# A change to a kernel

A Trainium2 kernel in raw Bass. Each change is traced through the code before it is run; then its result is given, and at the end why.

## The inputs

From the reference program:

~~~python
D_MODEL = 1024
BATCH = 1
SEQ = 2048
DEPTH = 1
DEC_BATCH = 1
DEC_SEQ = 32
PAST_LEN = 256
CHUNK = 64
N_META = 16
META_PAD = (-N_META) % CHUNK
HEAD_DIM = 64
A_HEADS = D_MODEL // 128
A_KV_HEADS = A_HEADS // 4
A_GROUP = A_HEADS // A_KV_HEADS
WINDOW = 128
WIN_CHUNKS = WINDOW // CHUNK
B_HEADS = D_MODEL // 256
SB_BLOCK = 128
C_HEADS = D_MODEL // 256
C_DK = HEAD_DIM
C_DV = HEAD_DIM
CONV_W = 4
GDN_CHUNK = 64
D_A = A_HEADS * HEAD_DIM
D_KV_A = A_KV_HEADS * HEAD_DIM
D_B = B_HEADS * HEAD_DIM
D_C = C_HEADS * C_DV
D_MIX = D_A + D_B + D_C
C_CONV = C_HEADS * (2 * C_DK + C_DV)
N_IN = D_A + 2 * D_KV_A + 3 * D_B + C_CONV + 2 * C_HEADS + D_MIX
RMS_EPS = 1e-6
NEG = -1e30
kernel_name = "hybrid_stream_swa_sb_gdn_step"
_drawn_inputs = setup_inputs
def setup_inputs(seed: int = 0) -> dict:
    key = jax.random.key(seed)
    ks = jax.random.split(key, 20)
    f32 = jnp.float32
    win_rows = min(WINDOW, PAST_LEN)
    nrm = lambda k, shape, scale: scale * jax.random.normal(k, shape, f32)
    dt = jnp.exp(jax.random.uniform(ks[15], (DEPTH, C_HEADS), f32, math.log(1e-3), math.log(1e-1)))
    return {
        'x_prompt': nrm(ks[0], (BATCH, SEQ, D_MODEL), 1.0),
        'x_sample': nrm(ks[1], (DEC_BATCH, DEC_SEQ, D_MODEL), 1.0),
        'cache_a_k': nrm(ks[2], (DEPTH, DEC_BATCH, win_rows, A_KV_HEADS, HEAD_DIM), 1.0),
        'cache_a_v': nrm(ks[3], (DEPTH, DEC_BATCH, win_rows, A_KV_HEADS, HEAD_DIM), 1.0),
        'cache_b_k': nrm(ks[4], (DEPTH, DEC_BATCH, PAST_LEN, B_HEADS, HEAD_DIM), 1.0),
        'cache_b_v': nrm(ks[5], (DEPTH, DEC_BATCH, PAST_LEN, B_HEADS, HEAD_DIM), 1.0),
        'state_c_conv': nrm(ks[6], (DEPTH, DEC_BATCH, CONV_W - 1, C_CONV), 1.0),
        'state_c_ssm': nrm(ks[7], (DEPTH, DEC_BATCH, C_HEADS, C_DK, C_DV), 0.1),
        'meta_tokens': nrm(ks[8], (N_META, D_MODEL), 1.0),
        'norm_pre': 1.0 + nrm(ks[9], (DEPTH, D_MODEL), 0.02),
        'norm_post': 1.0 + nrm(ks[10], (DEPTH, D_MODEL), 0.02),
        'w_in': nrm(ks[11], (DEPTH, D_MODEL, N_IN), D_MODEL ** -0.5),
        'w_out': nrm(ks[12], (DEPTH, D_MIX, D_MODEL), D_MIX ** -0.5),
        'sinks_a': nrm(ks[13], (DEPTH, A_HEADS), 0.5),
        'conv_c': nrm(ks[14], (DEPTH, CONV_W, C_CONV), CONV_W ** -0.5),
        'a_log_c': jnp.log(jax.random.uniform(ks[16], (DEPTH, C_HEADS), f32, 1.0, 16.0)),
        'dt_bias_c': dt + jnp.log(-jnp.expm1(-dt)),
        'onorm_c': 1.0 + nrm(ks[17], (DEPTH, C_DV), 0.02),
    }
def setup_inputs(seed=0):
    import zlib
    import numpy as np
    out = dict(_drawn_inputs(seed))
    spreads = {}
    factors = {}
    for name, (base, spread) in spreads.items():
        noise = np.random.default_rng([zlib.crc32(name.encode()), seed]).standard_normal(out[name].shape)
        drawn = base * np.exp(spread * noise) if base else spread * noise
        out[name] = __import__('jax').numpy.asarray(drawn.astype(out[name].dtype))
    for name, factor in factors.items():
        out[name] = (out[name] * factor).astype(out[name].dtype)
    return out
~~~

## The kernel

This version passes the check below. Parts that the changes do not touch are left out, as marked.

~~~python
from contextlib import ExitStack
import numpy as np
import concourse.bass as bass
from concourse import mybir
F32 = mybir.dt.float32
F32R = mybir.dt.float32r
BF16 = mybir.dt.bfloat16
ALU = mybir.AluOpType
ACT = mybir.ActivationFunctionType
AX = mybir.AxisListType
P = 128
D = 1024
KT = D // P
SEQ, NMETA, NSAMP, PAST, WIN = 2048, 16, 32, 256, 128
CH = 64
# ... lines 16 to 18 left out
SROW = ROW0 + SEQ
TILES = -(-(SROW + NSAMP) // P)
T = TILES * P
LAST = TILES - 1
SP0 = SROW - LAST * P
AH, AKV, BH, CHD = 8, 2, 4, 4
AG = AH // AKV
QA, KA, VA, QB, KB, VB, XC = 0, 512, 640, 768, 1024, 1280, 1536
AB, ZZ = 2304, 2312
VAW, VBW, ABW = 128, 256, 8
RV = VAW + VBW + ABW
SCALE = HD ** -0.5
NEG = -1e30
# ... lines 32 to 38 stand in the diff
NB = len(CBLOCKS)
SBLOCKS = [(max(PAD, CW * b), min(CW * (b + 1), SROW + NSAMP) - max(PAD, CW * b)) for b in range(NB)]
RAWZ = KT
LEVELS = 6
C_ID, C_TRI, C_BLK, C_LO, C_HI = 0, 128, 256, 384, 512
# ... lines 44 to 76 left out
def stream_layer(nc, io):
    top = ExitStack()
    with top:
# ... lines 80 to 84 left out
        def sb(name, shape, dt=F32, st=top):
            return st.enter_context(nc.sbuf_tensor(fresh(name), shape, dt))
        def pb(name, shape, st):
            return st.enter_context(nc.psum_tensor(fresh(name), shape, F32))
        def sem(name, st):
            return nc.alloc_semaphore(name=fresh(name))
# ... lines 91 to 93 left out
        base_flat = base[:, :, :].rearrange("p k t -> p (k t)")
        w_raw = base_flat[:, 0:KT * D].rearrange("p (k n) -> p k n", k=KT)
        mixers = top.enter_context(ExitStack())
# ... lines 97 to 101 left out
        mix, uT, sz, hs, cv = io["mix"], io["uT"], io["sz"], io["hs"], io["cv"]
        ident = cf[:, C_ID:C_ID + P]
# ... lines 104 to 112 left out
        def rows_and_conv(cx, acc, side, begun):
# ... lines 114 to 118 left out
            AT = SROW - CBLOCKS[NB - 1][0]
# ... lines 120 to 124 left out
            with ExitStack() as st:
# ... lines 126 to 189 left out
                with nc.Block() as block:
                    @block.sync
                    def _(sp):
# ... lines 193 to 215 left out
                        def store_split(n):
                            s, part = in_block(n)
# ... lines 218 to 221 left out
                        def store_conv(b, c):
                            c0, w = CBLOCKS[b]
# ... lines 224 to 337 left out
                    def _(act):
# ... lines 339 to 346 left out
                        def split_high(n):
                            b, (s, part) = n // BT, in_block(n)
                            act.wait_ge(kept, 2 * n + 2)
                            if b >= 2:
                                act.wait_ge(acc_ready, NC * (b - 1))
                                act.wait_ge(split_out[n % (2 * BT)], 32 * (n // (2 * BT)))
                            act.activation(h_hi[:, s, :, part], hf, ACT.Copy).then_inc(high, 1)
# ... lines 354 to 409 left out
                        def gate_sums():
# ... lines 411 to 413 left out
                            for c in range(2):
                                for par in range(2):
                                    half = slice(par * CH, par * CH + CH)
# ... lines 417 to 460 left out
                    def _(dve):
# ... lines 462 to 471 left out
                        def split_low(n):
                            s, part = in_block(n)
                            dve.wait_ge(high, n + 1)
                            dve.tensor_tensor(h_lo[:, s, :, part], hf, h_hi[:, s, :, part].bitcast(F32), ALU.subtract).then_inc(low, 1)
# ... lines 476 to 498 left out
                        def sample_rows():
                            ys = y[(NB - 1) % 2][:, :, AT:AT + NSAMP]
                            part = y[(NB - 1) % 2][:, :, AT + NSAMP:AT + 2 * NSAMP]
# ... lines 502 to 597 left out
                    def _(pe):
                        def turn(n):
                            pe.wait_ge(scaled, n + 1)
                            for half in range(2):
                                if n:
                                    pe.wait_ge(kept, 2 * n - 1 + half)
                                for k in range(KT // 2):
                                    at = (half * KT // 2 + k) * P
# ... lines 606 to 673 left out
        class SideProjection:
            def __init__(self, st, acc, tiles, sizes):
# ... lines 676 to 683 left out
                loads, last_use, recent, first = [0, 0], {}, (NB - 2) % 2, 0
# ... lines 685 to 715 left out
            def products(self, pe, first, count):
                for p in range(first, min(first + count, self.pieces)):
                    n, k = divmod(p, KT)
                    t, b, step = self.order[n]
                    z, width = self.step_slot[step], SBLOCKS[b][1]
# ... lines 721 to 733 left out
            def split_high(self, act, t):
                act.wait_ge(self.w_in_slot[t % 2], 32 * (t // 2 + 1))
                act.activation(self.w[:, self.slot[t], 0], self.raw[:, t % 2], ACT.Copy).then_inc(self.w_high, 1)
            def split_low(self, dve, t):
                dve.wait_ge(self.w_high, t + 1)
                w = self.w[:, self.slot[t]]
                dve.tensor_tensor(w[:, 1], self.raw[:, t % 2], w[:, 0].bitcast(F32), ALU.subtract).then_inc(self.w_low, 1)
            def keep(self, act, n):
                width = SBLOCKS[self.order[n][1]][1]
# ... lines 743 to 748 left out
            def load_rows(self, pool, done):
# ... lines 750 to 753 left out
                c0, width = SBLOCKS[self.order[self.step_end[step] - 1][1]]
# ... lines 755 to 757 left out
            def load(self, sp, t):
                if t >= len(self.tiles):
                    return
                at, segs = 0, self.tiles[t][0]
# ... lines 762 to 766 left out
            def store(self, sp, n):
                t, b, _ = self.order[n]
                c0, width = SBLOCKS[b]
# ... lines 770 to 782 left out
        def delta_net(cx, side, begun):
            with ExitStack() as st:
# ... lines 785 to 791 left out
                tg, dec, at, xt0, xc, rr, vn, oo, osq = (carve(4, CH) for _ in range(9))
# ... lines 793 to 799 left out
                prev_in, diff_done, first_zero, first_in = (sem(n, st) for n in ("prev_in", "diff_done", "first_zero", "first_in"))
# ... lines 801 to 823 left out
                part = lambda b: slice(b * CH, (b + 1) * CH)
                cols = lambda m: slice(m * P, (m + 1) * P)
                NL = LEVELS - 1
# ... lines 827 to 837 left out
                with nc.Block() as block:
# ... lines 839 to 901 left out
                    def _(pe):
# ... lines 903 to 944 left out
                        def level_x(m, l):
                            pe.wait_ge(xh_kept, NL * m + l)
                            pe.wait_ge(y_kept, NL * m + l)
                            for a in range(2):
                                for c in range(2):
                                    for b in range(2):
                                        turned, y = xh[part(b), a, c], yh[part(b), c, a]
                                        k_, m_ = (turned, y) if l < NL else (y, turned)
                                        last = pe.matmul(b_x[part(c), b, a], k_, m_, start=True, stop=True)
                            last.then_inc(z_ready, 1)
                        def read_state(c):
                            m, at0 = c // 2, (c % 2) * CH
# ... lines 957 to 962 left out
                            for h in range(4):
                                half = slice((h % 2) * CH, (h % 2) * CH + CH)
# ... lines 965 to 969 left out
                        def new_values(c):
                            m, at0 = c // 2, (c % 2) * CH
# ... lines 972 to 977 left out
                            half = slice(at0, at0 + CH)
# ... lines 979 to 981 left out
                        def update_state(c):
                            m, at0 = c // 2, (c % 2) * CH
                            half = slice(at0, at0 + CH)
# ... lines 985 to 990 left out
                        def outputs(c):
                            m, half = c // 2, part(c % 2)
# ... lines 993 to 1103 left out
                    def _(dve):
# ... lines 1105 to 1146 left out
                        def residual(c):
                            m, at0 = c // 2, (c % 2) * CH
                            half = slice(at0, at0 + CH)
# ... lines 1150 to 1157 left out
                        def values(c):
                            m, at0 = c // 2, (c % 2) * CH
                            half = slice(at0, at0 + CH)
# ... lines 1161 to 1171 left out
                        def finish(m):
# ... lines 1173 to 1179 left out
                            dve.tensor_tensor(oo[:, :, :], oo[:, :, :], b_vn[:, 1], ALU.add).then_inc(o_sum, 1)
# ... lines 1181 to 1183 left out
                            dve.tensor_reduce(oss[:, :], osq[:, :, :], AX.X, ALU.add).then_inc(o_rss, 1)
# ... lines 1185 to 1224 left out
        def a_key_stores(m):
            pk = io["p_a_k"][0, 0].rearrange("t h d -> t (h d)")
            sk = io["s_a_k"][0, 0].rearrange("t h d -> t (h d)")
            if m == LAST - 1:
                return [(pk[0:WIN - SP0, :], slice(SP0, P))]
            return [(pk[WIN - SP0:WIN, :], slice(0, SP0)), (sk[WIN - NSAMP:WIN, :], slice(SP0, SP0 + NSAMP))]
        def b_key_stores(m):
            pk = io["p_b_k"][0, 0].rearrange("t h d -> t (h d)")
            sk = io["s_b_k"][0, 0].rearrange("t h d -> t (h d)")
            if m == 0:
                return [(pk[0:P - PAD, :], slice(PAD, P))]
            if m == LAST:
                return [(pk[m * P - PAD:m * P - PAD + SP0, :], slice(0, SP0)), (sk, slice(SP0, SP0 + NSAMP))]
# ... lines 1238 to 1243 stand in the diff
                nsink, psink = (sb(n, [P, 2, AG], st=st) for n in ("nsink", "psink"))
                krow = sb("krow", [P, 2, P], st=st)
                pr = sb("pr", [P, 4, AG, 2 * P], st=st)
                pt = sb("pt", [P, 2, 2, AG, P], st=st)
                mx, nm, den, se, rd = (sb(n, [P, 4, AG], st=st) for n in ("mx", "nm", "den", "se", "rd"))
                b_sc = pb("b_sc", [P, 2, AG, 2 * P], st)
                b_pt = pb("b_pt", [P, 2, AG, P], st)
# ... lines 1251 to 1261 stand in the diff
                units = [(m, s) for m in range(TILES + 1) for s in range(AG // 2)]
                slots = [(j, u) for u in range(2) for j in range(AKV)]
                N = len(units)
                def keys(m):
                    return P if m == 0 else (WIN + NSAMP if m == TILES else 2 * P)
                def rows_of(m):
                    return NSAMP if m == TILES else P
                def key_tiles(m, j):
                    d = slice(j * HD, (j + 1) * HD)
                    if m == 0:
                        return [(vA[:, 0, d], slice(0, P), 0)]
                    if m == TILES:
                        new = slice(SP0, SP0 + NSAMP)
                        return [(vc[:, d], slice(0, P), 0), (vA[new, LAST, d], new, WIN)]
                    return [(vA[:, m - 1, d], slice(0, P), 0), (vA[:, m, d], slice(0, P), P)]
                with nc.Block() as block:
                    @block.sync
                    def _(sp):
                        def load_piece(i):
                            rows = slice(PIECES[i] * P if i else 0, PIECES[i + 1] * P)
                            sp.dma_start(reg[:, 0:5, rows], uT[0:5, :, rows].rearrange("k p t -> p k t")).then_inc(u_in[i], 16)
                        load_piece(0)
                        sp.dma_start(kc[:, :], io["cache_a_k"][0, 0].rearrange("t h d -> t (h d)")).then_inc(cache_in, 16)
# ... lines 1285 to 1303 stand in the diff
                            m, s = units[n]
                            R, K = rows_of(m), keys(m)
                            if n >= 2:
                                pe.wait_ge(exp_done, AG * (n - 1))
                            if s == 0 and m in PIECES[:-1]:
                                pe.wait_ge(u_in[PIECES.index(m)], 16)
                            half = [slice(j * CH, (j + 1) * CH) for j in range(AKV)]
                            q0 = SROW if m == TILES else m * P
                            for a in range(0, AG, 2):
                                if m < TILES:
                                    at = M_A0 if m == 0 else (M_A1 if m == 1 else M_A)
                                    pe.matmul(b_sc[:, n % 2, a:a + 2, 0:K], identb, wide(cb[:, at:at + K], 2), start=True, stop=False,
                                              skip_group_check=True)
                            for j, u in slots:
                                rows = u_first if m == 0 else reg
                                qh, at = rows[half[j], 2 * s + u, q0:q0 + R], 2 * j + u
                                if m < TILES:
                                    k0 = max(m - 1, 0) * P
                                    last = pe.matmul(b_sc[0:R, n % 2, at, 0:K], qh, rows[half[j], 4, k0:k0 + K], start=False, stop=True,
                                                     skip_group_check=True)
# ... lines 1324 to 1327 left out
                        def turn(n):
                            m, s = units[n]
                            R = rows_of(m)
# ... lines 1331 to 1339 left out
                        def values(n):
                            m, s = units[n]
                            R = rows_of(m)
                            pe.wait_ge(pt_kept_act, n + 1)
                            pe.wait_ge(pt_kept_dve, n + 1)
                            if n >= 4 and s == 0:
                                pe.wait_ge(o_kept, n // 2 - 1)
                            heads = [key_tiles(m, j) for j in range(AKV)]
                            for t in range(len(heads[0])):
                                for j in range(AKV):
                                    v, part, _ = heads[j][t]
                                    last = pe.matmul(b_o[j * CH:(j + 1) * CH, m % 2, 2 * s:2 * s + 2, 0:R], v, pt[part, n % 2, t, 2 * j:2 * j + 2, 0:R],
                                                     start=(t == 0), stop=(t == len(heads[0]) - 1))
                            last.then_inc(o_ready, 1)
                        for n in range(N + 4):
                            if n < N:
                                scores(n)
                            if n == 2:
                                pe.wait_ge(cache_in, 32)
                                pe.transpose(b_pt[:, 0, 0, :], kc[:, :], ident).then_inc(turned, 1)
# ... lines 1360 to 1367 left out
                        last.then_inc(krow_turned, 1)
                    @block.scalar
                    def _(act):
                        def exps(n):
                            m, s = units[n]
                            R, K = rows_of(m), keys(m)
# ... lines 1374 to 1380 left out
                            act.activation(se[0:R, n % 4, :], se[0:R, n % 4, :], ACT.Exp).then_inc(sink_exp, 1)
                        def keep(n):
                            m, s = units[n]
                            R = rows_of(m)
                            act.wait_ge(pt_ready, n + 1)
# ... lines 1386 to 1399 stand in the diff
                            x = pr[0:R, n % 4, :, 0:K]
                            pool.tensor_tensor(x, x, rd[0:R, n % 4, :].unsqueeze(2).to_broadcast([R, AG, K]), ALU.mult).then_inc(normed, 1)
                    @block.vector
                    def _(dve):
# ... lines 1404 to 1409 left out
                        def bias(n):
                            m, s = units[n]
                            R, K = rows_of(m), keys(m)
# ... lines 1413 to 1420 left out
                            dve.tensor_tensor(se[0:R, n % 4, :], psink[0:R, s], nm[0:R, n % 4, :], ALU.add).then_inc(sink_biased, 1)
                        def norm(n):
                            m, s = units[n]
                            R, K = rows_of(m), keys(m)
                            dve.wait_ge(sink_exp, n + 1)
                            dve.wait_ge(exp_done, AG * (n + 1))
                            dve.tensor_tensor(den[0:R, n % 4, :], den[0:R, n % 4, :], se[0:R, n % 4, :], ALU.add).then_inc(den_ready, 1)
# ... lines 1428 to 1431 left out
                        def keep(n):
                            m, s = units[n]
                            R = rows_of(m)
                            dve.wait_ge(pt_ready, n + 1)
                            if n >= 2:
                                dve.wait_ge(o_ready, n - 1)
                            part = key_tiles(m, 0)[-1][1]
                            if m == 0:
                                dve.memset(pt[:, n % 2, 1, :, :], 0.0).then_inc(pt_kept_dve, 1)
                            else:
                                dve.tensor_copy(pt[part, n % 2, 1, :, 0:R], b_pt[0:part.stop - part.start, 1, :, 0:R]).then_inc(pt_kept_dve, 1)
                        def keep_out(m):
                            dve.wait_ge(o_ready, 2 * m + 2)
                            q0, cnt = (SROW, NSAMP) if m == TILES else (m * P, SP0 if m == LAST else P)
                            dve.tensor_copy(reg[:, 0:AG, q0:q0 + cnt], b_o[:, m % 2, :, 0:cnt]).then_inc(o_kept, 1)
                        for n in range(N + 5):
# ... lines 1448 to 1453 left out
                            if n == 2:
                                dve.wait_ge(turned, 1)
                                dve.tensor_copy(kcT[:, :], b_pt[:, 0, 0, :]).then_inc(kct_kept, 1)
                            if n >= 5 and n % 2 == 0:
                                keep_out((n - 5) // 2)
                        dve.wait_ge(krow_turned, 1)
                        dve.tensor_copy(krow[:, :, :], b_pt[:, 0, 0:2, :]).then_inc(krow_kept, 1)
        def stick_breaking():
# ... lines 1462 to 1468 stand in the diff
                kcT = sb("kcT", [P, 2, PAST], st=st)
                keepb = sb("keepb", [P, 2, 2, KC], st=st)
                vcprev = sb("vcprev", [P, 2, VBW], st=st)
                vends = sb("vends", [32, VBW], st=st)
# ... lines 1473 to 1490 stand in the diff
                    for a in range(2):
                        if m == TILES:
                            steps.append((m, a, 0, PAST + NSAMP, True, True))
                            continue
                        L = (m + 1) * P
                        for k0 in range((L - 1) // KC * KC, -1, -KC):
                            steps.append((m, a, k0, min(KC, L - k0), k0 + KC >= L, k0 == 0))
# ... lines 1498 to 1501 left out
                row_end = [s + 1 for s, s_ in enumerate(steps) if s_[5]]
                HALF_ROW = (T + 1) // 2
# ... lines 1504 to 1515 left out
                GROUPS = -(-TILES // 2)
                krow_turned, krow_kept, krow_out = sem("krow_turned", st), sem("krow_kept", st), [sem(f"krow_out{i}", st) for i in range(2)]
                assert GROUPS <= TAIL
                def key_group(g):
                    return range(2 * g, min(2 * g + 2, TILES))
# ... lines 1521 to 1524 left out
                def key_tiles(s, hh):
                    m, a, k0, nk = steps[s][:4]
# ... lines 1527 to 1532 left out
                def keep_weights(eng, s, hh, copy):
                    eng.wait_ge(wt_ready, 2 * s + hh + 1)
                    if s >= 2:
                        eng.wait_ge(o_ready, s - 1)
                    R = rows_of(steps[s][0])
                    tiles_ = key_tiles(s, hh)
                    full = [t for t, x in enumerate(tiles_) if x[1].stop - x[1].start == P]
                    first = copy(wt[:, s % 2, hh, 0:len(full), 0:R], b_w[:, hh, 0:len(full), 0:R])
                    if len(full) == len(tiles_):
                        first.then_inc(wt_kept[hh], 1)
                    else:
                        first.then_inc(part_kept, 1)
                        copy(wt[new, s % 2, hh, len(full), 0:R], b_w[0:NSAMP, hh, len(full), 0:R]).then_inc(wt_kept[hh], 1)
                with nc.Block() as block:
                    @block.sync
                    def _(sp):
# ... lines 1549 to 1551 left out
                        sp.wait_ge(ends_zero, 1)
                        sp.dma_start(vends[0:LAST, :], prompt[P - PAD - 1:LAST * P - PAD:P, :]).then_inc(ends_in, 16)
                        sp.dma_start(vends[TILES:TILES + 1, :], sample[NSAMP - 1:NSAMP, :]).then_inc(ends_in, 16)
                        sp.dma_start(vcprev[1:P, 0, :], old[0:P - 1, :]).then_inc(cache_in, 16)
                        sp.dma_start(vcprev[:, 1, :], old[P - 1:2 * P - 1, :]).then_inc(cache_in, 16)
# ... lines 1557 to 1574 stand in the diff
                            for dst, src in pieces[len(pieces) * g // GROUPS:len(pieces) * (g + 1) // GROUPS]:
                                sp.dma_start(dst, src).then_inc(wo_in, 16)
                        for i in range(2):
                            sp.wait_ge(krow_out[i], krow_transfers(i, GROUPS))
                        sp.wait_ge(wo_in, 16 * len(pieces))
                    @block.tensor
                    def _(pe):
# ... lines 1582 to 1607 stand in the diff
                                    last = pe.matmul(b_z[0:R, s % 2, hh, at:at + w], identb[0:R, 0:R], cb[0:R, mask:mask + w], start=False,
                                                     stop=(n == len(masks) - 1), skip_group_check=True)
                            last.then_inc(z_ready, 1)
                        def turn(s):
                            R, c0 = rows_of(steps[s][0]), row_base(s) + steps[s][2]
                            for hh in range(2):
                                pe.wait_ge(prod_ready, 2 * s + hh + 1)
                                if s >= 1:
                                    pe.wait_ge(wt_kept[hh], s)
                                for t, (_, part, at) in enumerate(key_tiles(s, hh)):
                                    kn = part.stop - part.start
                                    last = pe.transpose(b_w[0:kn, hh, t, 0:R], prod[0:R, hh, c0 + at:c0 + at + kn], ident[0:R, 0:R])
                                last.then_inc(wt_ready, 1)
                        def values(s):
                            m, a, k0, nk, first, last_ = steps[s]
                            R = rows_of(m)
                            pe.wait_ge(wt_kept0, s + 1)
                            pe.wait_ge(wt_kept1, s + 1)
                            if first and rowno[s] >= 1:
                                pe.wait_ge(o_kept, rowno[s])
                            if m == TILES:
                                pe.wait_ge(vc_done, 2)
                            heads = [key_tiles(s, hh) for hh in range(2)]
                            for t in range(len(heads[0])):
                                for hh in range(2):
                                    v, part, at = heads[hh][t]
                                    last = pe.matmul(b_o[hh * CH:hh * CH + CH, 0:R], v, wt[part, s % 2, hh, t, 0:R],
                                                     start=(first and t == 0), stop=(last_ and t == len(heads[0]) - 1))
                            last.then_inc(o_ready, 1)
                        def turn_keys(g):
                            if g:
# ... lines 1639 to 1648 stand in the diff
                                scores(s)
                            if s == 3:
                                pe.wait_ge(ends_in, 32)
                                for a in range(2):
                                    last = pe.transpose(b_k[:, a * (TILES + 1):(a + 1) * (TILES + 1)], vends[0:TILES + 1, a * P:(a + 1) * P],
                                                        ident[0:TILES + 1, 0:TILES + 1])
                                last.then_inc(vend_ready, 1)
                            if s == CACHE:
                                pe.wait_ge(vend_kept, 1)
                                pe.wait_ge(cache_in, 112)
                                for a in range(2):
                                    for t in range(2):
                                        last = pe.transpose(b_k[:, (2 * a + t) * P:(2 * a + t + 1) * P], kc[:, t, a * P:(a + 1) * P], ident)
# ... lines 1662 to 1670 left out
                    def _(act):
                        def sigmoids(s):
                            m, a, k0, nk, first, last_ = steps[s]
                            R = rows_of(m)
# ... lines 1675 to 1677 left out
                            act.activation(keepb[0:R, s % 2, :, 0:nk], b_z[0:R, s % 2, :, 0:nk], ACT.Sigmoid, scale=-SCALE).then_inc(keep_ready, 1)
                        def keep_keys(g):
                            act.wait_ge(krow_turned, g + 1)
                            if g >= 2:
                                act.wait_ge(krow_out[g % 2], krow_transfers(g % 2, g))
                            width = VBW * len(key_group(g))
                            act.activation(krow[:, g % 2, 0:width], b_k[:, 0:width], ACT.Copy).then_inc(krow_kept, 1)
                        for s in range(N + 2):
                            if s < N:
                                sigmoids(s)
                            if s >= 2:
                                for hh in range(2):
                                    keep_weights(act, s - 2, hh, lambda o, i: act.activation(o, i, ACT.Copy))
                            if s < N:
                                if 0 <= s - (N - TAIL) < GROUPS:
# ... lines 1693 to 1709 stand in the diff
                            m, a, k0, nk, first, last_ = steps[s]
                            R, c0 = rows_of(m), row_base(s) + k0
                            if prod_free[s]:
                                dve.wait_ge(wt_ready, 2 * prod_free[s])
                            if first:
                                dve.memset(prod[0:R, :, c0 + nk:c0 + nk + 1], 1.0).then_inc(one_ready, 1)
# ... lines 1716 to 1719 left out
                        def scan(s, hh):
                            m, a, k0, nk, first, last_ = steps[s]
                            R, c0 = rows_of(m), row_base(s) + k0
                            kv = keepb[0:R, s % 2, hh, 0:nk][:, ::-1]
                            dve.tensor_tensor_scan(prod[0:R, hh, c0:c0 + nk][:, ::-1], kv, kv, prod[0:R, hh, c0 + nk:c0 + nk + 1],
# ... lines 1725 to 1732 stand in the diff
                                dve.tensor_copy(vend[:, :, :], b_k[:, 0:2 * (TILES + 1)].rearrange("p (a m) -> p a m", a=2)).then_inc(vend_kept, 1)
                                dve.wait_ge(vend_kept, 1)
                            if s == CACHE + 1:
                                dve.wait_ge(turned, 1)
                                dve.tensor_copy(kcT[:, :, :], b_k[:, :].rearrange("p (a k) -> p a k", a=2)).then_inc(kct_kept, 1)
                                dve.wait_ge(first_zero, 1)
                                dve.wait_ge(cache_in, 112)
                                dve.tensor_tensor(vc[:, :, :], vcprev[:, :, :], vc[:, :, :], ALU.subtract).then_inc(vc_done, 1)
                                dve.tensor_tensor(dnew[new, :], dnew[new, :], vnew[new, :], ALU.subtract).then_inc(vc_done, 1)
                            if s >= 4 and steps[s - 4][5]:
                                dve.wait_ge(o_ready, s - 3)
# ... lines 1744 to 1748 left out
        def output():
            with ExitStack() as st:
# ... lines 1751 to 1758 left out
                mix_in, x_in, y_out = ([sem(f"{n}{i}", st) for i in range(3)] for n in ("mix_in", "x_in", "y_out"))
                names = "gpost_in w_hi w_lo z_sig z_gated gated m_hi m_lo y_ready sq_done ln_done rstd_done normed summed".split()
                (gpost_in, w_hi, w_lo, z_sig, z_gated, gated, m_hi, m_lo, y_ready, sq_done, ln_done, rstd_done, normed,
                 summed) = (sem(n, st) for n in names)
# ... lines 1763 to 1784 left out
                with nc.Block() as block:
                    @block.sync
                    def _(sp):
                        def load(n, s, q):
                            c = slice(n * P, (n + 1) * P) if exact(n) else bass.ds(n * P, P)
                            reuse(sp, m_lo, n)
                            sp.dma_start(mtile(s), mix[:, :, c].rearrange("k p t -> p k t")).then_inc(mix_in[s], 16)
# ... lines 1792 to 1857 left out
                    def _(dve):
# ... lines 1859 to 1874 left out
                        for k in range(KT):
                            dve.wait_ge(w_hi, k + 1)
                            dve.tensor_tensor(wlo[:, k, :], w_raw[:, k, :], whi[:, k, :].bitcast(F32), ALU.subtract).then_inc(w_lo, 1)
# ... lines 1878 to 1884 left out
                    def _(pool):
# ... lines 1886 to 1888 left out
                        def result(n, s, q):
                            part = slice(CH, P) if exact(n) and n == 0 else slice(0, SP0 + NSAMP if exact(n) and n == LAST else P)
# ... lines 1891 to 1894 left out
                            pool.tensor_tensor(yy[part, s], yy[part, s], xres[part, s, :], ALU.add).then_inc(summed, 1)
# ... lines 1896 to 1898 left out
                            elif exact(n) and n == LAST:
                                pool.dma_start(yp[SEQ - SP0:SEQ, :], yy[0:SP0, s]).then_inc(y_out[s], 16)
                                pool.dma_start(io["y_sample"][0], yy[SP0:SP0 + NSAMP, s]).then_inc(y_out[s], 16)
# ... lines 1902 to 1915 left out
        cx = {n: sb("cx_" + n, [P, TILES, 4], st=mixers) for n in ("g", "ngc", "beta", "eg", "neg_eg", "ekd")}
        cx["gl"] = sb("cx_gl", [P, TILES, 2, 2], st=mixers)
        cx["S"] = sb("cx_S", [P, 2, 2, HD], st=mixers)
        pair = lambda c0, g: [(c0 + g * HD, HD), (c0 + (AG + g) * HD, HD)]
        tile = lambda c0: [(c0, P)]
        qk_tiles = [pair(QA, g) for g in range(AG)] + [tile(c) for c in (KA, QB, QB + P, KB, KB + P)]
        z_tiles = [(segs, sz[n]) for n, segs in enumerate([pair(ZZ, g) for g in range(AG)] + [tile(ZZ + AH * HD + i * P) for i in range(4)])]
        fill = ExitStack()
        acc = pb("acc", [P, 2, 512], fill)
        side = SideProjection(fill, acc, [(segs, uT[n]) for n, segs in enumerate(qk_tiles)] + z_tiles, (6, 6, 5))
# ... lines 1926 to 1932 stand in the diff
        stage(output)
_INS = ["x_prompt", "x_sample", "cache_a_k", "cache_a_v", "cache_b_k", "cache_b_v", "state_c_conv", "state_c_ssm", "meta_tokens",
        "norm_pre", "norm_post", "w_in", "w_out", "sinks_a", "conv_c", "a_log_c", "dt_bias_c", "onorm_c"]
_OUTS = [("y_prompt", (1, SEQ, D)), ("y_sample", (1, NSAMP, D)),
# ... lines 1937 to 1940 left out
         ("s_b_k", (1, 1, NSAMP, BH, HD)), ("s_b_v", (1, 1, NSAMP, BH, HD)),
         ("s_c_conv", (1, 1, 3, 768)), ("s_c_ssm", (1, 1, CHD, HD, HD))]
def build(nc, arrays):
    io = {}
    for name, a in arrays.items():
        io[name] = nc.dram_tensor("in_" + name, a.shape, mybir.dt.from_np(a.dtype), kind="ExternalInput").ap()
    for name, shape in _OUTS:
        io[name] = nc.dram_tensor("out_" + name, shape, F32, kind="ExternalOutput").ap()
    for name, tiles in (("mix", KT), ("uT", 9), ("sz", KT), ("cv", 6)):
        io[name] = nc.dram_tensor(name + "_scratch", (tiles, P, T), F32, kind="Internal").ap()
    io["hs"] = nc.dram_tensor("hs_scratch", (2, KT, P, T), F32, kind="Internal").ap()
# ... lines 1952 to 1961 left out
~~~

## The check

Each version is built for the chip and then run in the instruction-level simulator with its race detector on. The run must end, and the outputs must be finite and agree with the reference within bounds. A version can fail by a data race, a semaphore race, a deadlock, NaN or inf, wrong values, a read of memory that it has not written, or a refusal by the build. The simulator fills memory that was never written with NaN and refuses most reads of bytes that still belong to an earlier tile. The race detector takes semaphore waits and drains, with what follows from them, as order. Queue order serves between TensorE's matmuls and transposes, except in the row-tile case below; on another engine it does not order a compute instruction's write after an earlier compute instruction's read, whatever the distance. It also counts as data races, when nothing orders them, two engines on one PSUM bank and 32-partition quadrant, reads included; two matmuls from different row tiles of one tiling mode into one bank and quadrant; and two Pool instructions in which different Q7 cores both read or both write the same 16 partitions, the cores being counted from each operand's start partition. A wait on an engine's compute instruction covers its earlier compute instructions. Most reads of SBUF or PSUM bytes last written under another tensor's name are refused, padding included.

## Change 1, to the kernel above

~~~diff
--- before.py
+++ after.py
@@ -32,7 +32,6 @@
 LN_EXP = "natural_log_exp_and_others"
 BLOCKS = [(512 * b, min(512, T - 512 * b)) for b in range(-(-T // 512))]
 NBLK = len(BLOCKS)
-SWAPPED = 3
 BT = 3
 CW = BT * P
 CBLOCKS = [(CW * b, min(CW, T - CW * b)) for b in range(-(-T // CW))]
@@ -1238,6 +1237,7 @@
             return [(pk[m * P - PAD:(m + 1) * P - PAD, :], slice(0, P))]
         def window_attention():
             with ExitStack() as st:
+                reg = sb("reg", [P, 5, T], st=st)
                 kc = sb("kc", [P, P], st=st)
                 vc = sb("vc", [P, P], st=st)
                 kcT = sb("kcT", [P, P], st=st)
@@ -1251,11 +1251,14 @@
                 b_o = pb("b_o", [P, 2, AG, P], st)
                 names = ("cache_in turned kct_kept nsink_ready scores_ready max_ready bias_ready exp_done sink_biased sink_exp "
                          "den_ready recip_ready normed pt_ready pt_kept_act pt_kept_dve o_ready o_kept "
-                         "swapped krow_turned krow_kept krow_out").split()
+                         "qk_high qk_low krow_turned krow_kept krow_out").split()
                 (cache_in, turned, kct_kept, nsink_ready, scores_ready, max_ready, bias_ready, exp_done, sink_biased, sink_exp,
                  den_ready, recip_ready, normed, pt_ready, pt_kept_act, pt_kept_dve, o_ready, o_kept,
-                 swapped, krow_turned, krow_kept, krow_out) = (sem(n, st) for n in names)
-                spilled = [sem(f"spilled{b}", st) for b in range(NBLK)]
+                 qk_high, qk_low, krow_turned, krow_kept, krow_out) = (sem(n, st) for n in names)
+                spilled = sem("spilled", st)
+                qk_in = [sem(f"qk_in{b}", st) for b in range(NBLK)]
+                qk_raw = qk_parts[:, 1].bitcast(F32)
+                SPLIT = 6
                 PIECES = [1, 2, 4, 8, 12, TILES]
                 u_in = [sem(f"u_in{i}", st) for i in range(len(PIECES) - 1)]
                 vA = vrow
@@ -1285,19 +1288,17 @@
                         sp.dma_start(vc[:, :], io["cache_a_v"][0, 0].rearrange("t h d -> t (h d)")).then_inc(cache_in, 16)
                         for i in range(1, len(PIECES) - 1):
                             load_piece(i)
-                        for b in range(SWAPPED):
-                            c0, w = BLOCKS[b]
-                            sp.wait_ge(o_kept, 4 * b + 5)
-                            sp.dma_start(mix[0:4, :, c0:c0 + w].rearrange("k p t -> p k t"), reg[:, 0:4, c0:c0 + w]).then_inc(spilled[b], 16)
-                            sp.dma_start(reg[:, 4:6, c0:c0 + w], uT[7:9, :, c0:c0 + w].rearrange("k p t -> p k t")).then_inc(swapped, 16)
-                            sp.wait_ge(spilled[b], 16)
-                            sp.dma_start(reg[:, 0:2, c0:c0 + w], uT[5:7, :, c0:c0 + w].rearrange("k p t -> p k t")).then_inc(swapped, 16)
-                        sp.wait_ge(swapped, 32 * SWAPPED)
+                        for b, (c0, w) in enumerate(BLOCKS):
+                            sp.dma_start(qk_raw[:, :, c0:c0 + w], uT[5:9, :, c0:c0 + w].rearrange("k p t -> p k t")).then_inc(qk_in[b], 16)
+                        for b, (c0, w) in enumerate(BLOCKS):
+                            sp.wait_ge(o_kept, min(4 * b + 4, TILES + 1) if b < NBLK - 1 else TILES + 1)
+                            sp.dma_start(mix[0:4, :, c0:c0 + w].rearrange("k p t -> p k t"), reg[:, 0:4, c0:c0 + w]).then_inc(spilled, 16)
                         sp.wait_ge(krow_kept, 1)
                         for n, m in enumerate((LAST - 1, LAST)):
                             for dst, part in a_key_stores(m):
                                 sp.dma_start(dst, krow[part, n, :]).then_inc(krow_out, 16)
                         sp.wait_ge(krow_out, 48)
+                        sp.wait_ge(spilled, 16 * NBLK)
                     @block.tensor
                     def _(pe):
                         def scores(n):
@@ -1386,14 +1387,25 @@
                             if n >= 2:
                                 act.wait_ge(o_ready, n - 1)
                             act.activation(pt[:, n % 2, 0, :, 0:R], b_pt[:, 0, :, 0:R], ACT.Copy).then_inc(pt_kept_act, 1)
+                        def split_high(m):
+                            act.wait_ge(qk_in[m // 4], 16)
+                            act.activation(qk_parts[:, 0, :, m * P:(m + 1) * P], qk_raw[:, :, m * P:(m + 1) * P], ACT.Copy).then_inc(qk_high, 1)
                         for n in range(N + 3):
                             if n >= 3:
                                 keep(n - 3)
                             if n < N:
                                 exps(n)
+                            if SPLIT <= n < SPLIT + TILES:
+                                split_high(n - SPLIT)
                     @block.gpsimd
                     def _(pool):
+                        def split_low(m):
+                            part = slice(m * P, (m + 1) * P)
+                            pool.wait_ge(qk_high, m + 1)
+                            pool.tensor_tensor(qk_parts[:, 1, :, part], qk_raw[:, :, part], qk_parts[:, 0, :, part].bitcast(F32), ALU.subtract).then_inc(qk_low, 1)
                         for n, (m, s) in enumerate(units):
+                            if SPLIT + 1 <= n < SPLIT + 1 + TILES:
+                                split_low(n - SPLIT - 1)
                             R, K = rows_of(m), keys(m)
                             pool.wait_ge(exp_done, AG * (n + 1))
                             pool.wait_ge(recip_ready, n + 1)
@@ -1462,7 +1474,6 @@
             KC = 512
             TAIL = 12
             CACHE = 12
-            QS, KS = 0, 4
             with ExitStack() as st:
                 kc = sb("kc", [P, 2, VBW], st=st)
                 vc = sb("vc", [P, 2, VBW], st=st)
@@ -1473,18 +1484,21 @@
                 dnew, vnew = (sb(n, [P, VBW], st=st) for n in ("dnew", "vnew"))
                 vend = sb("vend", [P, 2, TILES + 1], st=st)
                 prod = sb("prod", [P, 2, 2 * (T + 1)], st=st)
+                kraw = sb("kraw", [P, 2, 2, 2 * P], st=st)
+                ostage = base_flat[:, KT * D:KT * D + 4 * P].rearrange("p (r t) -> p r t", r=4)
+                q_hi, q_lo, k_hi, k_lo = (qk_parts[:, part, 2 * i:2 * i + 2, :] for i in range(2) for part in range(2))
                 wt = sb("wt", [P, 2, 2, 4, P], st=st)
                 b_z = pb("b_z", [P, 2, 2, KC], st)
                 b_w = pb("b_w", [P, 2, 4, P], st)
                 b_o = pb("b_o", [P, 512], st)
                 krow = sb("krow", [P, 2, 2 * VBW], st=st)
                 b_k = pb("b_k", [P, 2 * VBW], st)
-                spilled = [sem(f"spilled{b}", st) for b in range(NBLK)]
-                qk_in = [sem(f"qk_in{b}", st) for b in range(NBLK)]
                 names = ("cache_in turned kct_kept z_ready keep_ready one_ready prod_ready wt_ready wt_kept0 wt_kept1 "
-                         "o_ready o_kept part_kept o_stored wo_in vend_ready vend_kept first_zero vc_done ends_zero ends_in").split()
+                         "o_ready o_kept part_kept wo_in vend_ready vend_kept first_zero vc_done ends_zero ends_in").split()
                 (cache_in, turned, kct_kept, z_ready, keep_ready, one_ready, prod_ready, wt_ready, wt_kept0, wt_kept1,
-                 o_ready, o_kept, part_kept, o_stored, wo_in, vend_ready, vend_kept, first_zero, vc_done, ends_zero, ends_in) = (sem(n, st) for n in names)
+                 o_ready, o_kept, part_kept, wo_in, vend_ready, vend_kept, first_zero, vc_done, ends_zero, ends_in) = (sem(n, st) for n in names)
+                o_stored = [sem(f"o_stored{i}", st) for i in range(4)]
+                kraw_in = [sem(f"kraw_in{i}", st) for i in range(2)]
                 wt_kept = (wt_kept0, wt_kept1)
                 steps = []
                 for m in range(TILES + 1):
@@ -1557,18 +1571,22 @@
                         sp.dma_start(vnew[new, :], sample).then_inc(cache_in, 16)
                         sp.dma_start(dnew[SP0:SP0 + 1, :], old[PAST - 1:PAST, :]).then_inc(cache_in, 16)
                         sp.dma_start(dnew[SP0 + 1:SP0 + NSAMP, :], sample[0:NSAMP - 1, :]).then_inc(cache_in, 16)
-                        for b in range(SWAPPED, NBLK):
-                            c0, w = BLOCKS[b]
-                            sp.dma_start(mix[0:4, :, c0:c0 + w].rearrange("k p t -> p k t"), reg[:, 0:4, c0:c0 + w]).then_inc(spilled[b], 16)
-                            sp.dma_start(reg[:, KS:KS + 2, c0:c0 + w], uT[7:9, :, c0:c0 + w].rearrange("k p t -> p k t")).then_inc(qk_in[b], 16)
-                            sp.wait_ge(spilled[b], 16)
-                            sp.dma_start(reg[:, QS:QS + 2, c0:c0 + w], uT[5:7, :, c0:c0 + w].rearrange("k p t -> p k t")).then_inc(qk_in[b], 16)
                         wo = io["w_out"][0]
                         pieces = [(w_raw[j * CH:(j + 1) * CH, g, :], wo[(j * AG + g) * HD:(j * AG + g + 1) * HD, :])
                                   for g in range(AG) for j in range(AKV)]
                         pieces += [(w_raw[:, k, :], wo[k * P:(k + 1) * P, :]) for k in range(AG, KT)]
+                        def load_keys(g):
+                            if g >= GROUPS:
+                                return
+                            c0, c1 = key_group(g)[0] * P, (key_group(g)[-1] + 1) * P
+                            if g >= 2:
+                                sp.wait_ge(krow_turned, g - 1)
+                            sp.dma_start(kraw[:, g % 2, :, 0:c1 - c0], uT[7:9, :, c0:c1].rearrange("k p t -> p k t")).then_inc(kraw_in[g % 2], 16)
+                        load_keys(0)
+                        load_keys(1)
                         for g in range(GROUPS):
                             sp.wait_ge(krow_kept, g + 1)
+                            load_keys(g + 2)
                             for m in key_group(g):
                                 for dst, part in b_key_stores(m):
                                     sp.dma_start(dst, krow[part, g % 2, (m % 2) * VBW:(m % 2 + 1) * VBW]).then_inc(krow_out[g % 2], 16)
@@ -1582,26 +1600,25 @@
                         def scores(s):
                             m, a, k0, nk, first, last_ = steps[s]
                             R = rows_of(m)
-                            if first and a == 0 and m % 4 == 0 and SWAPPED <= m // 4 < NBLK:
-                                pe.wait_ge(qk_in[m // 4], 32)
                             if s >= 2:
                                 pe.wait_ge(keep_ready, s - 1)
                             q0 = SROW if m == TILES else m * P
                             masks = [(nk - P, M_B)] if first else []
                             if m == TILES:
                                 masks = [(PAST, M_B)]
+                                for i, q_ in enumerate((q_hi, q_lo)):
+                                    for hh in range(2):
+                                        half = slice(hh * CH, hh * CH + CH)
+                                        pe.matmul(b_z[0:R, s % 2, hh, 0:PAST], q_[half, a, q0:q0 + R].bitcast(F32), kcT[half, a, :], start=(i == 0), stop=(i == 1),
+                                                  skip_group_check=True)
+                                k0, at0, width = SROW, PAST, NSAMP
+                            else:
+                                at0, width = 0, nk
+                            for i, (q_, k_) in enumerate(((q_hi, k_hi), (q_hi, k_lo), (q_lo, k_hi))):
                                 for hh in range(2):
                                     half = slice(hh * CH, hh * CH + CH)
-                                    pe.matmul(b_z[0:R, s % 2, hh, 0:PAST], reg[half, QS + a, q0:q0 + R], kcT[half, a, :], start=True, stop=True)
-                                for hh in range(2):
-                                    half = slice(hh * CH, hh * CH + CH)
-                                    last = pe.matmul(b_z[0:R, s % 2, hh, PAST:nk], reg[half, QS + a, q0:q0 + R], reg[half, KS + a, SROW:SROW + NSAMP],
-                                                     start=True, stop=False, skip_group_check=True)
-                            else:
-                                for hh in range(2):
-                                    half = slice(hh * CH, hh * CH + CH)
-                                    last = pe.matmul(b_z[0:R, s % 2, hh, 0:nk], reg[half, QS + a, q0:q0 + R], reg[half, KS + a, k0:k0 + nk],
-                                                     start=True, stop=not masks, skip_group_check=True)
+                                    last = pe.matmul(b_z[0:R, s % 2, hh, at0:at0 + width], q_[half, a, q0:q0 + R], k_[half, a, k0:k0 + width],
+                                                     start=(i == 0), stop=(i == 2 and not masks), skip_group_check=True)
                             for hh in range(2):
                                 for n, (at, mask) in enumerate(masks):
                                     w = min(P, nk - at)
@@ -1639,10 +1656,11 @@
                                 pe.wait_ge(krow_kept, g)
                             else:
                                 pe.wait_ge(kct_kept, 1)
+                            pe.wait_ge(kraw_in[g % 2], 16 * (g // 2 + 1))
                             for m in key_group(g):
                                 for a in range(2):
                                     at = (m % 2) * VBW + a * P
-                                    last = pe.transpose(b_k[:, at:at + P], reg[:, KS + a, m * P:(m + 1) * P], ident)
+                                    last = pe.transpose(b_k[:, at:at + P], kraw[:, g % 2, a, (m % 2) * P:(m % 2 + 1) * P], ident)
                             last.then_inc(krow_turned, 1)
                         for s in range(N + 3):
                             if s < N:
@@ -1693,17 +1711,20 @@
                                     keep_keys(s - (N - TAIL))
                     @block.gpsimd
                     def _(pool):
-                        def store_outputs(b, tiles_done):
-                            c0, w = BLOCKS[b]
-                            pool.wait_ge(o_kept, 2 * tiles_done)
-                            pool.dma_start(mix[4:6, :, c0:c0 + w].rearrange("k p t -> p k t"), reg[:, QS:QS + 2, c0:c0 + w]).then_inc(o_stored, 16)
+                        def store_output(row):
+                            m, a = row // 2, row % 2
+                            q0, cnt = (SROW, NSAMP) if m == TILES else (m * P, SP0 if m == LAST else P)
+                            pool.wait_ge(o_kept, row + 1)
+                            pool.dma_start(mix[4 + a, :, q0:q0 + cnt], ostage[:, row % 4, 0:cnt]).then_inc(o_stored[row % 4], 16)
+                            if m == LAST:
+                                pool.dma_start(mix[4 + a, :, SROW + NSAMP:T], ostage[:, row % 4, SP0 + NSAMP:P]).then_inc(o_stored[row % 4], 16)
                         pool.memset(vends[:, :], 0.0).then_inc(ends_zero, 1)
                         pool.wait_ge(ends_zero, 1)
                         pool.memset(vcprev[0:1, 0, :], 0.0).then_inc(first_zero, 1)
-                        for b in range(NBLK - 1):
-                            store_outputs(b, 4 * (b + 1))
-                        store_outputs(NBLK - 1, TILES + 1)
-                        pool.wait_ge(o_stored, 16 * NBLK)
+                        for row in range(2 * TILES + 2):
+                            store_output(row)
+                        for i in range(4):
+                            pool.wait_ge(o_stored[i], 16 * (len(range(i, 2 * TILES + 2, 4)) + ((2 * LAST) % 4 <= i <= (2 * LAST + 1) % 4)))
                     @block.vector
                     def _(dve):
                         def open_row(s):
@@ -1725,8 +1746,10 @@
                                                    ALU.mult, ALU.bypass).then_inc(prod_ready, 1)
                         def keep_out(row):
                             m, a = row // 2, row % 2
-                            q0, cnt = (SROW, NSAMP) if m == TILES else (m * P, SP0 if m == LAST else P)
-                            dve.tensor_scalar(reg[:, QS + a, q0:q0 + cnt], b_o[:, 0:cnt], vend[:, a, m:m + 1], None, ALU.add).then_inc(o_kept, 1)
+                            cnt = NSAMP if m == TILES else P
+                            if row >= 4:
+                                dve.wait_ge(o_stored[row % 4], 16 * (row // 4))
+                            dve.tensor_scalar(ostage[:, row % 4, 0:cnt], b_o[:, 0:cnt], vend[:, a, m:m + 1], None, ALU.add).then_inc(o_kept, 1)
                         for s in range(N + 4):
                             if s == 4:
                                 dve.wait_ge(vend_ready, 1)
@@ -1926,7 +1949,7 @@
         stage(rows_and_conv, cx, acc, side, 8)
         stage(delta_net, cx, side, 8)
         fill.close()
-        reg = sb("reg", [P, 6, T], st=mixers)
+        qk_parts = sb("qk_parts", [P, 2, 4, T], F32R, st=mixers)
         stage(window_attention)
         stage(stick_breaking)
         mixers.close()
~~~

### Trace

1. The hunks, in order.
 - `SWAPPED` goes.
 - Window: `reg` becomes `[P, 5, T]` inside that stage.
 - Window semaphores: `swapped` and the per-block `spilled` list go. `qk_high`, `qk_low`, one `spilled` and `qk_in[0..4]` come; `qk_raw` is the F32 view of `qk_parts[:, 1]`.
 - Window sync: loads `uT[5:9]` into `qk_raw` and spills all five blocks of `reg`.
 - ScalarE gains `split_high`, Pool gains `split_low`.
 - Stick: `kraw`, `ostage`, four q/k views, `o_stored[4]`, `kraw_in[2]`; the block swap loop is replaced by `load_keys`.
 - Stick scores: three F32R products plus two F32 cache products. `turn_keys` reads `kraw`.
 - Outputs pass through `ostage` row by row, on DVE and Pool.
 - `qk_parts [P, 2, 4, T]` F32R replaces `reg` in `mixers`.

2. Sizes. `SROW` = 2112 and `SP0` = 64 fit the later indices with T = 2176, TILES = 17, LAST = 16, NBLK = 5 (blocks of 512, the last of 128). The line for `ROW0` is left out; 64 is the value that fits `CH` and 16 meta rows.

3. Space. `qk_parts` takes 8·2176·4 = 69632 bytes and the window's `reg` 43520, where the old `reg` took 52224. The stick stage grows by 17408 for q/k and 4096 for `kraw`. The shapes of `base`, `vrow` and the constants are left out, so no total can be formed. `ostage` ends at float 8192 + 512 = 8704 of `base_flat`; whether `base` reaches that far is not printed. `w_raw` ends at 8192, so the two views are disjoint.

4. Are the window loads ordered with the splits? SP issues `qk_in[b]` without a wait, one DMA per semaphore. `split_high(m)` waits `qk_in[m // 4]` ≥ 16: m = 0 takes semaphore 0, m = 7 takes 1, m = 16 takes 4. It reads `qk_raw` and writes part 0. `split_low(m)` waits `qk_high` ≥ m + 1, then overwrites part 1 in place, element by element. ScalarE's read of the same bytes precedes that write by this wait, and the DMA write precedes it through ScalarE's own wait.

5. Trips and deadlock. N = 36. ScalarE splits at n = 6..22, Pool at n = 7..23, both inside their loops. At n = 7 Pool waits for ScalarE's trip 6, where `exps(6)` stands first, with `keep(3)` ahead of it. Of Pool's work, `keep(3)` needs only unit 3 normalised, an earlier Pool instruction. At n = 23 it is trip 22 and `keep(19)`. No cycle forms.

6. Pool legality. Both operands and the output lie in SBUF, all 128 partitions from 0, so each Q7 core keeps its own 16 partitions from one Pool instruction to the next. The output is F32R. DVE already does such subtractions in `split_low` of the projection; the Trainium skill does not say whether Pool's F32R write, or a DMA through an F32 view of F32R memory, meets a check. This remains a small doubt.

7. Does anything order `qk_low`, which nobody waits on? The last split precedes Pool's `normed` increments for n = 23..35. The later transposes need those normalised units, and a wait on an engine's compute instruction covers its earlier compute instructions. The stick matmuls come in a later stage behind these.

8. Spills. Formerly `o_kept` ≥ 4b + 5 was needed since row 4's keys were overwritten next; that overwrite is gone. Block 0 waits 4 (tiles 0..3), block 3 waits 16, block 4 waits 18. Tile 17's outputs land in columns 2112..2143 of block 4, so 18 covers them. Columns 2144..2175 keep the loaded q values, as before. `spilled` is read once, at 80, after all five, so no partial count is used, and it holds the stage open until `reg` has been read.

9. View order. The generator runs i = 0 with parts 0, 1, then i = 1: `q_hi, q_lo, k_hi, k_lo`. `uT[5:7]` is q and `uT[7:9]` is k, as in the removed lines. All 17 tiles are split, so column 2112 onward has a writer for the sample step.

10. Scores, ordinary step. Each `(s % 2, hh)` of `b_z` is one 2 KiB bank, and hh picks the row tile, so the two row tiles use different banks. i = 0 starts the whole width nk ≤ 512, i = 1, 2 add, then the mask adds with `start=False`. The stop flag is deferred when masks exist. The missing `q_lo·k_lo` term is of second order.

11. Scores, m = 17. The cache group starts and finishes on columns 0..255 with both F32 operands. Then i = 0 on columns 256..287 sets `start=True` in the same bank. Does this spoil the cache scores? The Trainium skill's PSUM page says `first_mm` clears bits and not data, and no later matmul writes columns 0..255; the mask has `at = PAST`, width 32. The scores survive.

12. `kraw`. Groups 0 and 1 load at once. `load_keys(2)` waits `krow_turned` ≥ 1, so slot 0 has been transposed. `turn_keys(2)` waits `kraw_in[0]` ≥ 32; the first load was already consumed, so only one load per slot is in flight. Group 8 loads 128 columns and reads 128. In SP's loop `krow_kept` ≥ g + 1 already implies `krow_turned` ≥ g + 1, so `load_keys(g + 2)` adds no block.

13. The removed `qk_in` waits in stick guarded swapped blocks of `reg`; nothing in the printed stick code reads `reg` any more.

14. `ostage`. Row 4 waits `o_stored[0]` ≥ 16, one store; row 17 waits slot 1 at 64, rows 1, 5, 9, 13; row 35 waits slot 3 at 128, eight stores. The store of row r waits `o_kept` ≥ r + 1. Rows 32 and 33 issue two DMAs each, on slots 0 and 1, which no later row reuses; the final waits are 160, 160, 144, 144, as the stores count. Pool's store depends only on DVE's earlier row, so no cycle arises.

15. Coverage of `mix[4:6]`. Tile 16 writes 2048..2111 and 2144..2175, tile 17 writes 2112..2143. For tile 16 DVE now reads all 128 columns of `b_o`; `values` writes `0:R`. Stick's `rows_of` is left out, but R = 128 there is what its window twin gives. The padding rows carry finite results.

16. The riskiest new access is the in-place split over the DMA's bytes, closed by `pool.wait_ge(qk_high, m + 1)`. Next is the reuse of `ostage`, closed by `dve.wait_ge(o_stored[row % 4], 16 * (row // 4))`. Space and the F32R producer check stay open but show no fault in the printed lines. The forecast is a pass, with a build refusal as the main alternative.

Verdict before the run: it passes the check (chance of passing: 75 in 100).

### Result

The version passed the check. It also gave the right result on a Trainium2 chip.

## Why change 1 passed

A near version produced NaN or inf:

~~~text
NonfiniteError: mix_scratch has 8192 nan elements, 6.25%
~~~

From that version to this one:

~~~diff
--- before.py
+++ after.py
@@ -1717,4 +1717,6 @@
                             pool.wait_ge(o_kept, row + 1)
                             pool.dma_start(mix[4 + a, :, q0:q0 + cnt], ostage[:, row % 4, 0:cnt]).then_inc(o_stored[row % 4], 16)
+                            if m == LAST:
+                                pool.dma_start(mix[4 + a, :, SROW + NSAMP:T], ostage[:, row % 4, SP0 + NSAMP:P]).then_inc(o_stored[row % 4], 16)
                         pool.memset(vends[:, :], 0.0).then_inc(ends_zero, 1)
                         pool.wait_ge(ends_zero, 1)
@@ -1723,5 +1725,5 @@
                             store_output(row)
                         for i in range(4):
-                            pool.wait_ge(o_stored[i], 16 * len(range(i, 2 * TILES + 2, 4)))
+                            pool.wait_ge(o_stored[i], 16 * (len(range(i, 2 * TILES + 2, 4)) + ((2 * LAST) % 4 <= i <= (2 * LAST + 1) % 4)))
                     @block.vector
                     def _(dve):
@@ -1745,5 +1747,5 @@
                         def keep_out(row):
                             m, a = row // 2, row % 2
-                            cnt = NSAMP if m == TILES else (SP0 if m == LAST else P)
+                            cnt = NSAMP if m == TILES else P
                             if row >= 4:
                                 dve.wait_ge(o_stored[row % 4], 16 * (row // 4))
~~~

The easiest place to break was the tail of `mix[4:6]`. The old `store_outputs` copied whole blocks of `reg`, `c0:c0 + w`, so columns 2144 to 2175 received the q values left in `reg`. The new code stores row by row, and the two last tiles cover only 2048..2111 (`SP0`) and 2112..2143 (`NSAMP`).

Two lines fill the gap. `cnt = NSAMP if m == TILES else P` makes the last full tile's `ostage` slot valid in columns 96 to 127. `pool.dma_start(mix[4 + a, :, SROW + NSAMP:T], ostage[:, row % 4, SP0 + NSAMP:P])` stores them.

The near version lacks both. Its message gives 8192 NaN elements at 6.25%, so the access covers 131072 = 8·128·128 elements, and 8192 = 2·128·32: two mix tiles, 128 partitions, 32 columns. The message names only `mix_scratch`; the reader is likely the load `mix[:, :, c]` of the last tile in `output`. The rule comes from the check: memory never written holds NaN.

The extra store also needs its count: slots 0 and 1 end at 160, slots 2 and 3 at 144, as the final wait computes.

The trace in hindsight. The forecast was right. Step 15 decided it: it lists 2048..2111, 2144..2175 and 2112..2143, which leave no gap, and it notes that DVE now covers all 128 columns of tile 16. Step 14's final counts 160, 160, 144, 144 recount correctly. 

Step 16 ranks other accesses as riskiest, although the near version broke at the tail of step 15. Step 15 took R = 128 from the window's `rows_of`, since the stick one is left out. Step 7 relied on left-out lines of `turn`, and step 2 on the value of `ROW0`. The result settles the space total of step 3 and the operand doubt of step 6: the build accepted both.

To carry over. When whole-block stores to a scratch tensor become per-tile stores, add up the stored column ranges up to the full width that a later stage loads, padding included. Check also that the staging buffer is written over each stored range and that the completion counts include every added store.
